# A change to a kernel

A Trainium2 kernel in raw Bass. Each change is traced through the code before it is run; then its result is given, and at the end why.

## The inputs

From the reference program:

~~~python
D_MODEL = 1024
BATCH = 1
SEQ = 256
DEPTH = 2
CTX_LEN = 256
GRID_W = 64
N_MIXERS = 2
N_HEADS = 8
HEAD_DIM = 64
V_DIM = 2 * HEAD_DIM
QK_WIDTH = N_HEADS * 2 * HEAD_DIM
V_WIDTH = N_HEADS * V_DIM
ROPE_THETA = 10000.0
ROPE_PAIRS = HEAD_DIM // 4
N_FOURIER_GROUPS = 4
FOURIER_GROUP = D_MODEL // N_FOURIER_GROUPS
D_FF = 2816
N_MOD = 9
Q_BLOCK = 128
EPS = 1e-6
N_ATTN_LAYERS = (DEPTH + N_MIXERS - 1) // N_MIXERS
N_FOURIER_LAYERS = DEPTH // N_MIXERS
DEPTH_2 = 1
CHUNK = 64
SB_BLOCK = 128
SB_HEADS = 8
SB_HEAD_DIM = 64
SB_WIDTH = SB_HEADS * SB_HEAD_DIM
RET_HEADS = 8
RET_QK_DIM = 64
RET_V_DIM = 128
RET_QK_WIDTH = RET_HEADS * RET_QK_DIM
RET_V_WIDTH = RET_HEADS * RET_V_DIM
IN_COLS = 3 * SB_WIDTH + 2 * RET_QK_WIDTH + 2 * RET_V_WIDTH
N_BRANCHES = 2
ROPE_BASE = 10000.0
N_GROUPS = 4
EXPERTS_PER_GROUP = 4
N_EXPERTS = N_GROUPS * EXPERTS_PER_GROUP
TOP_K_IN_GROUP = 2
D_FF_EXPERT = 512
_drawn_inputs = setup_inputs
def setup_inputs(seed=0):
    out = dict(first_inputs(seed))
    for name, value in second_inputs(seed + 1).items():
        if name != "x":
            out[name + "_2"] = value
    return out
def setup_inputs(seed=0):
    import zlib
    import numpy as np
    out = dict(_drawn_inputs(seed))
    spreads = {}
    factors = {'attn_q_g': 3.68,
     'attn_k_g': 4.026,
     'attn_lam_q1': 3.816,
     'attn_lam_k1': 5.071,
     'attn_lam_q2': 3.929,
     'attn_lam_k2': 8.0,
     'norm_mix_g_2': 2.679,
     'b_gate_2': 6.304,
     'ret_norm_g_2': 5.062,
     'norm_ffn_g_2': 3.184,
     'b_group_router_2': 4.149,
     'b_expert_router_2': 4.061,
     'norm_final_g_2': 2.841}
    for name, (base, spread) in spreads.items():
        noise = np.random.default_rng([zlib.crc32(name.encode()), seed]).standard_normal(out[name].shape)
        drawn = base * np.exp(spread * noise) if base else spread * noise
        out[name] = __import__('jax').numpy.asarray(drawn.astype(out[name].dtype))
    for name, factor in factors.items():
        out[name] = (out[name] * factor).astype(out[name].dtype)
    return out
~~~

## The kernel

This version passes the check below. Parts that the changes do not touch are left out, as marked.

~~~python
from contextlib import ExitStack
import numpy as np
import concourse.bass as bass
from concourse import mybir
F32 = mybir.dt.float32
F32R = mybir.dt.float32r
ALU = mybir.AluOpType
ACT = mybir.ActivationFunctionType
AX_X = mybir.AxisListType.X
P = 128
D = 1024
KD = D // P
SEQ = 256
CTX = 256
BOTH = SEQ + CTX
X_COLS = slice(CTX, BOTH)
D_FF = 2816
N_MOD = 9
EPS = 1e-6
U = 4
HEADS = 8
LAM_INIT = 0.2
THIRDS = (8, 8, 6)
MOD_W = 256
MOD_UNITS = N_MOD * D // MOD_W
MOD_NEED = 2 * D // MOD_W
MOD_FIRST = 3 * D // MOD_W
# ... lines 28 to 34 left out
ROW_BATCH = 4
QUAD_LAG = 6
QUADS = MOD_JOBS // ROW_TILES
GATE_ROWS_AT = {3: 8, 4: 9, 6: 10, 7: 11}
BATCH_COPY_AT = {7: 2, 19: 3, 35: 4, 51: 5, 63: 6}
BATCH_TURN_AT = {10: 2, 22: 3, 38: 4, 54: 5, 66: 6}
# ... lines 41 to 46 stand in the diff
EXP_FF = 512
BIG = 1e30
SLOTS = 5 * P
SLOTS_FIRST = 2 * P
# ... lines 51 to 61 left out
EARLY_HEADS = 6
# ... lines 63 to 101 left out
def make_constants():
    c = np.zeros((P, N_CONST), np.float32)
    def put(name, a):
        at, n = CONST[name]
# ... lines 106 to 116 left out
        for dst in range(P):
# ... lines 118 to 121 left out
    before = (i[:, None] < i[None, :]).astype(np.float32)
# ... lines 123 to 134 left out
    pos = np.where((j < 32)[:, None], (t // 64)[None, :], (t % 64)[None, :]).astype(np.float32)
    ang = (pos * freq16[j % 16][:, None]).astype(np.float32)
    put("cosA", np.cos(ang.astype(np.float64)))
    put("sinA", np.sin(ang.astype(np.float64)))
    freq32 = (np.float32(10000.0) ** (-(np.arange(32, dtype=np.float32)) / 32)).astype(np.float32)
    ang = (t[None, :].astype(np.float32) * freq32[i % 32][:, None]).astype(np.float32)
    put("cosB", np.cos(ang.astype(np.float64)))
    put("sinB", np.sin(ang.astype(np.float64)))
    gamma = 1.0 - 2.0 ** (-5.0 - np.arange(HEADS, dtype=np.float64))
# ... lines 144 to 152 stand in the diff
    rows = np.concatenate([np.arange(SLOTS), np.arange(4), 256 + P * np.arange(4), np.arange(3) , [0]])
# ... lines 154 to 164 stand in the diff
        table[name] = (r, rounds, nk)
        r += rounds
    return table
def stream():
    def ffn(name):
        for t, size in enumerate(THIRDS):
            yield f"{name}.up{t}", 2 * size // U, KD
            yield f"{name}.down{t}", KD // U, size
    yield from ffn("l0f1")
# ... lines 174 to 192 left out
def build(nc, t, out):
    ph = phases()
# ... lines 195 to 198 left out
    with ExitStack() as ctx:
# ... lines 200 to 214 left out
        xs = sb("xs", KD * BOTH)
# ... lines 216 to 224 left out
        modc = sb("modc", 3 * 72)
# ... lines 226 to 233 left out
        sq = sb("sq", 2 * BOTH)
        sqsum = sb("sqsum", BOTH)
        rs = sb("rs", BOTH)
        rv_at = place[0]
        rv_ = sb("rv_", BOTH)
        rstd = sb("rstd", BOTH)
# ... lines 240 to 243 left out
        hhi = sb("hhi", KD * BOTH, F32R)
        hlo = sb("hlo", KD * BOTH, F32R)
# ... lines 246 to 265 left out
        A = At(region)
        QKW = SEQ + BOTH
# ... lines 268 to 285 left out
        oT = sb("oT", HEADS * SEQ, at=A.at)
        A.at += 4 * HEADS * SEQ
# ... lines 288 to 296 stand in the diff
        sbv = A("sbv", 2 * 512)
        rq = A("rq", 4 * SEQ)
        rk = A("rk", 4 * SEQ)
        rvt = A("rvt", 2 * D)
# ... lines 301 to 308 left out
        A = At(region)
# ... lines 310 to 327 left out
        ps = ctx.enter_context(nc.psum_tensor("ps", [P, 8 * 512], F32))
        def bank(b, n=512, first=0, parts=slice(0, P)):
            return ps[parts, 512 * b + first:512 * b + first + n]
# ... lines 331 to 335 left out
        evacuated = sem("evacuated")
# ... lines 337 to 350 left out
        sq_ready = sem("sq_ready")
        sq_used = sem("sq_used")
        sq_summed = sem("sq_summed")
        f_ready = sem("f_ready")
        var_ready = sem("var_ready")
        rstd_ready = sem("rstd_ready")
# ... lines 357 to 409 left out
        def y_done(p):
# ... lines 411 to 421 left out
        def const(name, cols_=None):
            at, n = CONST[name]
            return cst[:, at:at + (n if cols_ is None else cols_)]
# ... lines 425 to 433 left out
        def row_unit(m):
# ... lines 435 to 437 left out
            dst = mod_early[4 + j] if j < 4 else modw[:, (j - 4) * KD * MOD_W:(j - 3) * KD * MOD_W]
            return 1, MOD_UNITS - MOD_LATE + j, dst, slot_landed[j], 32
        def chunk(x, c, width=None, part=slice(0, BOTH)):
            width = width or (NORM_W if x is nhi or x is nlo else BOTH)
            w = (part.stop if part.stop is not None else width) - (part.start or 0)
            return x[:, bass.ds(c * width + (part.start or 0), w)]
# ... lines 444 to 465 left out
        FOURIER_NORM = 4
        LATE_HIDDEN = sum(THIRDS)
# ... lines 468 to 474 stand in the diff
            at = 72 * c + 24 * s
            return modc[:, at:at + KD].unsqueeze(2).to_broadcast([P, KD, SHIFT_COLS])
        S = {}
# ... lines 478 to 481 left out
        for name in ("in_lam", "v_done", "qk_summed", "in_dft", "in_dec0", "in_dec1", "in_router", "router_scaled",
# ... lines 483 to 515 left out
        def _(sp):
# ... lines 517 to 570 left out
            def ffn(name, w_gu, w_d, mods=False):
                at = 0
                for th, size in enumerate(THIRDS):
                    r0, rounds, _ = ph[f"{name}.up{th}"]
                    cuts = MOD_CUTS[th] if mods else (0, rounds)
                    for i0, i1 in zip(cuts, cuts[1:]):
                        if r0 + i0 == 0:
                            continue
                        def up(i):
                            for u in range(U):
                                slab(i + r0, u, KD, cols_of(w_gu, 2 * i + (at + u // 2 + (D_FF // P if u % 2 else 0))))
                                if mods:
                                    mod_load(i + r0, u, r0 + i0)
                        if i1 - i0 > 1:
                            with sp.Fori(i0, i1) as i:
                                up(i)
                        else:
                            up(i0)
                    r0, rounds, _ = ph[f"{name}.down{th}"]
                    for i in range(rounds):
                        for u in range(U):
                            c = U * i + u
                            slab(r0 + i, u, size, k128(w_d[at * P:(at + size) * P, :])[:, :, c * P:(c + 1) * P])
                            if mods:
                                mod_load(r0 + i, u, r0 + i)
                    at += size
# ... lines 597 to 606 left out
            def late_units(js):
                for j in js:
                    if j == 4:
                        sp.wait_ge(mod_jobs, MOD_JOBS)
                    l, m, dst, landed_, _ = row_unit(MOD_FIRST + j)
                    mod_unit(l, m, dst[:, :], landed_)
            sp.wait_ge(slab_done, U * ph["l0f1.down2"][0])
# ... lines 614 to 622 left out
            sp.wait_ge(evacuated, 4 * ph["k"][0])
            sp.wait_ge(mod_first_done, len(BATCH_BANK))
            for i, name in enumerate(("attn_lam_q1", "attn_lam_k1", "attn_lam_q2", "attn_lam_k2")):
                sp.dma_start(lamv[:, 64 * i:64 * i + 64], t[name][0:1, :].to_broadcast([P, 64])).then_inc(S["in_lam"], 16)
            sp.dma_start(half_rows[:, :], t["half_rows"]).then_inc(S["in_lam"], 16)
            plain("v", w, 2 * KD)
            plain("wo", t["attn_w_o"][0], 0)
            ffn("l0f2", t["ffn2_w_gu"][0], t["ffn2_w_d"][0])
            sp.wait_ge(evacuated, 4 * ph["l0f2.up0"][0])
# ... lines 632 to 637 stand in the diff
                plain(name, w, c0)
            def decay_load(h):
                if h >= 2:
# ... lines 641 to 648 left out
            sp.wait_ge(evacuated, 4 * ph["sbq"][0])
# ... lines 650 to 653 left out
            sp.dma_start(rbias[:, 0:4], t["b_group_router_2"][0:1, :].to_broadcast([P, 4])).then_inc(S["in_router"], 16)
            sp.dma_start(rbias[:, 4:20], t["b_expert_router_2"][0:1, :].to_broadcast([P, 16])).then_inc(S["in_router"], 16)
# ... lines 656 to 662 left out
            sp.dma_start(gfin[:, :], t["norm_final_g_2"].rearrange("(a n) -> a n", a=1).to_broadcast([P, D])).then_inc(S["in_router"], 16)
# ... lines 664 to 686 left out
        def _(act):
# ... lines 688 to 733 left out
            def row_copy(batch):
# ... lines 735 to 740 left out
                nc.scalar.activation(row_buffer(batch), bank(BATCH_BANK[batch], MOD_W), ACT.Copy).then_inc(mod_rows_copied, 1)
            def hidden_pair(r, p, T, j, split0, split1):
# ... lines 743 to 745 left out
                act.wait_ge(evacuated, U * r + 2 * p + 2)
                nc.scalar.activation(chunk(hhi, j, part=tok(T)), hf[:, p * BOTH:p * BOTH + T], ACT.Copy).then_inc(hhi_ready, 1)
# ... lines 748 to 753 stand in the diff
            def hidden_pair_late(r, p, h, j, split0, split1):
                act.wait_ge(evacuated, U * r + 2 * p + 2)
                nc.scalar.activation(sg[:, p * BOTH:p * BOTH + SEQ], nt[:, p * BOTH:p * BOTH + SEQ], ACT.Silu, bias=bcol[:, 2 * p:2 * p + 1]).then_inc(sg_ready, 1)
                split0()
                act.wait_ge(f_ready, h + 1)
                nc.scalar.activation(chunk(hhi, j, part=X_COLS), hf[:, p * BOTH:p * BOTH + SEQ], ACT.Copy).then_inc(hhi_ready, 1)
                split1()
            h_at = [0]
            def ffn(name, T, squares=None, mods=False, late=None):
                for th, size in enumerate(THIRDS):
                    key = f"{name}.up{th}"
                    r0, rounds, nk = ph[key]
                    def up(i, last):
                        n_k = next_nk(key) if last else nk
                        for p in range(2):
                            def split(u):
                                split_hi(i + (r0 + 1), u, n_k)
                                if mods:
                                    mod_scale(i + r0, u, r0)
                            if T == SEQ:
                                hidden_pair_late(i + r0, p, 2 * i + (h_at[0] + p), 2 * i + p, lambda: split(2 * p), lambda: split(2 * p + 1))
                                continue
                            hidden_pair(i + r0, p, T, 2 * i + p, lambda: split(2 * p), lambda: split(2 * p + 1))
                            if mods and U * (r0 + i) + 2 * p + 1 in BATCH_COPY_AT:
                                row_copy(BATCH_COPY_AT[U * (r0 + i) + 2 * p + 1])
                    if mods:
                        for i in range(rounds):
                            up(i, i == rounds - 1)
                    else:
                        run(act, rounds, up)
                    if T == SEQ:
                        h_at[0] += size
                    plain(f"{name}.down{th}", squares=squares if th == len(THIRDS) - 1 else None,
                          mods=0 if mods and th < len(THIRDS) - 1 else None, late=late if th == len(THIRDS) - 1 else None,
                          side=(lambda c: row_copy(BATCH_COPY_AT[U * ph[f"{name}.down{th}"][0] + c])
                                if U * ph[f"{name}.down{th}"][0] + c in BATCH_COPY_AT else None) if mods else None)
            def square(s, T, k, after):
                if after:
                    act.wait_ge(evacuated, after)
                if k == 1 and s:
                    act.wait_ge(sq_summed, s)
                if k >= 2:
                    act.wait_ge(sq_used, (KD - 1) * s + k - 1)
                nc.scalar.activation(sq[:, (k % 2) * BOTH:(k % 2) * BOTH + T], chunk(xs, k, part=tok(T)), ACT.Square).then_inc(sq_ready, 1)
# ... lines 798 to 820 stand in the diff
                return s, lambda k: acol[:, 24 * c + 8 * part + k:24 * c + 8 * part + k + 1], (c, part)
            act.dma_start(cst[:, 0:N_CONST_FIRST], t["consts"][:, 0:N_CONST_FIRST]).then_inc(in_const, 16)
            for dst, src in vector_rows():
                act.dma_start(dst, src).then_inc(in_vec, 16)
# ... lines 825 to 839 left out
            def first_hi(k):
                if k == 0:
                    act.wait_ge(first_gain, 1)
                src = x_rstd[k // 4][:, k % 4 * BOTH:(k % 4 + 1) * BOTH]
                for c in range(2):
                    at = CTX * (1 - c)
                    ins = nc.scalar.activation(chunk(nhi, k, part=slice(at, at + SEQ)), src[:, at:at + SEQ], ACT.Identity,
                                               bias=modc[:, 72 * c + k:72 * c + k + 1], scale=acol[:, 24 * c + k:24 * c + k + 1])
# ... lines 848 to 857 left out
            def qk_square(n):
# ... lines 859 to 862 left out
                if n < HEADS:
                    src, dst = qk[:, h * QKW + SEQ:(h + 1) * QKW], sq[:, (h % 2) * BOTH:(h % 2 + 1) * BOTH]
                else:
                    src, dst = qk[:, h * QKW:h * QKW + SEQ], sq[:, (h % 2) * BOTH:(h % 2) * BOTH + SEQ]
# ... lines 867 to 880 left out
            def keep_v(c, half):
# ... lines 882 to 885 left out
                dst = vv[:, 2 * half * D:2 * (half + 1) * D].rearrange("p (t n) -> p t n", t=2)[:, :, c * 2 * P:(c + 1) * 2 * P]
# ... lines 887 to 893 left out
            def exps(n):
# ... lines 895 to 897 left out
                for c in range(2):
                    ti = 2 * (n % 2) + c
                    nc.scalar.activation(ee[:, ti * BOTH:(ti + 1) * BOTH], bank(4 + ti), ACT.Exp, bias=mx[:, ti:ti + 1],
                                         scale=0.125, accum_out=rsum[:, ti:ti + 1]).then_inc(S["exp_done"], 1)
            def turned_copy(n):
# ... lines 903 to 906 left out
                dst = aTs[h % 2][:, :].rearrange("p (k n) -> p k n", k=4)[:, :, q * P:(q + 1) * P]
# ... lines 908 to 914 left out
            def o_hi(h):
                act.wait_ge(S["on_full"], h + 1)
                nc.scalar.activation(chunk(nhi, h, part=slice(0, SEQ)), oT[:, h * SEQ:(h + 1) * SEQ], ACT.Copy).then_inc(S["on_hi"], 1)
            last = 2 * HEADS - 1
# ... lines 919 to 938 left out
                o_hi(h)
            plain("wo", squares=(2, SEQ), late=mod_late(2, 0, 2))
# ... lines 941 to 954 stand in the diff
            norm_root(6, SEQ)
            def rows_hi(k):
                act.wait_ge(nt_ready, scaled_before(6) + k + 1)
                nc.scalar.activation(chunk(nhi, k, part=slice(0, SEQ)), nt[:, (k % 2) * BOTH:(k % 2) * BOTH + SEQ], ACT.Copy).then_inc(nhi_ready, 1)
            plain("sbq", side=rows_hi)
            plain("sbk", side=lambda c: rows_hi(U + c))
            def beside(T):
                for c in range(4):
                    if T == SBO_AT[c]:
                        act.wait_ge(S["sbo_done"], c + 1)
                        nc.scalar.activation(chunk(nhi, c, part=X_COLS), bank(6, SEQ), ACT.Copy).then_inc(S["sb_hi"], 1)
                for c in range(4):
                    if T == Z_AT[c]:
# ... lines 968 to 972 left out
                        nc.scalar.activation(wk(0), wk(1), ACT.Ln, bias=const("ones", 1)).then_inc(S["sp_done"], 1)
# ... lines 974 to 1019 left out
            def gather_hi(k, first):
                act.wait_ge(S["g_ps"], (0 if first else KD) + k + 1)
                src = bank(k, SEQ) if first else bank(4 + k % 4, SLOTS - SLOTS_FIRST)
                at = k * SLOTS + (0 if first else SLOTS_FIRST)
                nc.scalar.activation(xghi[:, at:at + (SLOTS_FIRST if first else SLOTS - SLOTS_FIRST)], src, ACT.Copy,
                                     scale=col("norm_ffn", k)).then_inc(S["g_hi"], 1)
# ... lines 1026 to 1095 left out
        def _(dve):
# ... lines 1097 to 1140 left out
            def late_lo(late, k):
                s, gain, set_ = late
# ... lines 1143 to 1151 left out
            def late_split(name):
                r0, rounds, _ = ph[name]
                split_lo(r0 + rounds, U - 1, next_nk(name))
# ... lines 1155 to 1233 left out
            def ffn(name, T, gate, squares, mods=False, late=None):
                for th, size in enumerate(THIRDS):
                    key = f"{name}.up{th}"
                    r0, rounds, nk = ph[key]
                    def up(i, last):
                        n_k = next_nk(key) if last else nk
                        for p in range(2):
                            def split(u):
                                split_lo(i + (r0 + 1), u, n_k)
                                if mods:
                                    mod_job(i + r0, u)
                            if T == SEQ:
                                hidden_pair_late(i + r0, p, 2 * i + (h_at[0] + p), 2 * i + p, lambda: split(2 * p), lambda: split(2 * p + 1))
                                continue
                            hidden_pair(i + r0, p, T, 2 * i + (h_at[0] + p), 2 * i + p, lambda: split(2 * p), lambda: split(2 * p + 1))
                    if mods:
                        for i in range(rounds):
                            up(i, i == rounds - 1)
                    else:
                        run(dve, rounds, up)
                    h_at[0] += size
                    if mods and th == 0:
                        first_gates()
                    plain(f"{name}.down{th}", add_to_x(T, gate), mods=0 if mods and th < len(THIRDS) - 1 else None,
                          squares=(squares, T) if th == len(THIRDS) - 1 else None, late=late if th == len(THIRDS) - 1 else None,
                          side=layer_columns if mods and th == 1 else None)
# ... lines 1260 to 1272 left out
            def add_to_x(T, gate):
                def evac(u, c):
                    g = gate(c)
                    for i, (col_, at) in enumerate(zip(g, (T - SEQ, 0))):
                        x = chunk(xs, c, part=slice(BOTH - T + at, BOTH - T + at + SEQ))
                        ins = v.scalar_tensor_tensor(out=x, in0=bank(u, SEQ, at), scalar=col_, in1=x, op0=ALU.mult, op1=ALU.add)
                    ins.then_inc(evacuated, 1)
# ... lines 1280 to 1291 stand in the diff
                    for b, at in zip(shift(k), (T - SEQ, 0)):
                        part = slice(BOTH - T + at, BOTH - T + at + SEQ)
                        f = nt[:, (k % 2) * BOTH + at:(k % 2) * BOTH + at + SEQ]
                        ins = v.scalar_tensor_tensor(out=chunk(nlo, k, part=part), in0=f, scalar=b,
# ... lines 1296 to 1314 stand in the diff
                return lambda k: [acol[:, 24 * c + 8 * s + k:24 * c + 8 * s + k + 1] for c in sets]
            def mod_shift(sets, s):
                return lambda k: [modc[:, 72 * c + 24 * s + k:72 * c + 24 * s + k + 1] for c in sets]
# ... lines 1318 to 1321 left out
            def take_mod(sets, l, b0, b1, last=True):
                for i, (k, cond) in enumerate(sets):
                    ins = v.tensor_tensor(modc[:, 72 * k + b0:72 * k + b1], modps[:, 72 * l + b0:72 * l + b1, cond],
# ... lines 1325 to 1348 left out
            for i in range(8):
                dve.wait_ge(x_rows_turned, i + 1)
                half, tc = i % 2, i // 2
                dst = xs[:, :].rearrange("p (k n) -> p k n", k=KD)[:, 4 * half:4 * half + 4, tc * P:(tc + 1) * P]
# ... lines 1353 to 1368 left out
            def first_scale(k):
                src = x_rstd[k // 4][:, k % 4 * BOTH:(k % 4 + 1) * BOTH]
# ... lines 1371 to 1375 left out
            def first_lo(k):
                dve.wait_ge(nhi_ready, k + 1)
                dve.wait_ge(nt_ready, k + 1)
                v.tensor_tensor(chunk(nlo, k, part=slice(0, BOTH)), nt[:, (k % 2) * BOTH:(k % 2 + 1) * BOTH],
                                chunk(nhi, k, part=slice(0, BOTH)).bitcast(F32), ALU.subtract).then_inc(nlo_ready, 1)
# ... lines 1381 to 1393 left out
                gate_cols(XC, 0)
            ffn("l0f1", BOTH, gates_of((0, 1), 0), 1, mods=True)
# ... lines 1396 to 1404 stand in the diff
                return evac
            plain("k", keep(lambda c: qk[:, bass.ds(c * QKW + SEQ, BOTH)], BOTH))
# ... lines 1407 to 1415 left out
            def qk_inverse(i):
                x = slice(0, BOTH) if i == 0 else slice(BOTH, QKW)
                dve.wait_ge(S["qk_summed"], HEADS * (i + 1))
                v.tensor_scalar(tq[0:2 * HEADS, x], bank(5 - i, BOTH if i == 0 else SEQ, parts=slice(0, 2 * HEADS)), 1.0 / 64, EPS, ALU.mult, ALU.add).then_inc(S["qk_var"], 1)
# ... lines 1420 to 1485 left out
            def o_inverse(i):
                x = slice(i * SEQ, (i + 1) * SEQ)
                sums = bank(4, SEQ, SEQ, parts=slice(0, HEADS)) if i else bank(2, SEQ, SEQ, parts=slice(0, HEADS))
# ... lines 1489 to 1499 left out
            last = 2 * HEADS - 1
# ... lines 1501 to 1532 left out
            plain("wo", add_to_x(SEQ, gates_of((0,), 1)), squares=(2, SEQ), late=mod_late(2, 0, 2))
            late_norm(mod_late(2, 0, 2), "wo")
            dve.wait_ge(rstd_ready, 3)
# ... lines 1536 to 1547 stand in the diff
            mix_late = (6, lambda k: col("norm_mix", k), None)
            ffn("l1f2", SEQ, gates_of((2,), 2), 6, late=mix_late)
            late_norm(mix_late, "l1f2.down2")
            dve.wait_ge(rstd_ready, 7)
            def rows_lo(k):
                dve.wait_ge(nhi_ready, splits_before(7) + k + 1)
                v.tensor_tensor(chunk(nlo, k, part=slice(0, SEQ)), nt[:, (k % 2) * BOTH:(k % 2) * BOTH + SEQ],
                                chunk(nhi, k, part=slice(0, SEQ)).bitcast(F32), ALU.subtract).then_inc(nlo_ready, 1)
            def rows_norm(k):
                if k >= 2:
                    dve.wait_ge(nlo_ready, splits_before(7) + k - 1)
                v.scalar_tensor_tensor(out=nt[:, (k % 2) * BOTH:(k % 2) * BOTH + SEQ], in0=chunk(xs, k, part=X_COLS), scalar=col("norm_mix", k),
                                       in1=rstd[:, 0:SEQ], op0=ALU.mult, op1=ALU.mult).then_inc(nt_ready, 1)
                if k:
                    rows_lo(k - 1)
            def scaled_chunks_of(x):
                def evac(u, c):
                    v.tensor_tensor(x[:, c * SEQ:(c + 1) * SEQ], bank(u, SEQ), rstd[:, 0:SEQ], ALU.mult).then_inc(evacuated, 1)
# ... lines 1566 to 1568 left out
            def rows_of(x, width):
                def evac(p, c):
                    dst = x[:, :].rearrange("p (t n) -> p t n", t=2)[:, :, c * 2 * P:(c + 1) * 2 * P]
                    v.tensor_copy(dst, bank(2 * p).rearrange("p (t n) -> p t n", t=2)).then_inc(evacuated, 2)
# ... lines 1573 to 1699 left out
                link(v.scalar_tensor_tensor(out=l3[:, h], in0=bank(6 + h, 20), scalar=tn("rstd", 2)[:, h:h + 1], in1=rbias[:, :], op0=ALU.mult, op1=ALU.add))
# ... lines 1701 to 1713 left out
            link(v.tensor_scalar(tn("late", 3), slot_row("three"), cm, 4.0, ALU.add, ALU.is_ge))
            v.tensor_tensor(order[:, 1:4], tn("late", 3), slot_row("three"), ALU.add).then_inc(S["rt_order"], 1)
# ... lines 1716 to 1757 left out
            v.tensor_copy(w5[:, :, 4:5], tn2("rstd", 1))
# ... lines 1759 to 1821 left out
                v.scalar_tensor_tensor(out=out_t[:, h * D:(h + 1) * D], in0=x_tok[:, h * D:(h + 1) * D], scalar=tn("rstd", 2)[:, h:h + 1],
                                       in1=gfin[:, :], op0=ALU.mult, op1=ALU.mult).then_inc(S["fin_out"], 1)
        @block.tensor
        def _(pe):
# ... lines 1826 to 1950 left out
            def ffn(name, T, norm, mods=False, squares=None):
                n_up, part_up = (N_COLS_LATE, X_SHIFT) if T == SEQ else (T, tok(T))
                for th, size in enumerate(THIRDS):
                    r0, rounds, nk = ph[f"{name}.up{th}"]
                    def up(i, first=False):
                        for u in range(U):
                            start = isinstance(i, int) and r0 + i == 0
                            if first and u < 2:
                                if u == 0:
                                    first_pair(r0, nk, n_up, nhi, nlo, part_up, late(norm) if T == SEQ else normed(norm), start)
                            else:
                                slab(i + r0, u, nk, n_up, nhi, nlo, part_up, start)
                            if mods:
                                row_steps(U * (r0 + i) + u)
                    if mods:
                        for i in range(rounds):
                            up(i, th == i == 0)
                    elif th == 0:
                        up(0, True)
                        rounds_of(1, rounds, up)
                    else:
                        rounds_of(0, rounds, up)
                    r0, rounds, nk = ph[f"{name}.down{th}"]
                    for i in range(rounds):
                        for u in range(U):
                            c = U * i + u
                            if c < 2:
                                if c == 0:
                                    first_pair(r0, nk, T, hhi, hlo, tok(T), lambda k: pe.wait_ge(hlo_ready, h_at[0] + k + 1))
                            else:
                                slab(r0 + i, u, nk, T, hhi, hlo, tok(T))
                            if mods:
                                row_steps(U * (r0 + i) + u)
                    h_at[0] += size
                if squares:
                    norm_sum(*squares)
# ... lines 1987 to 2064 left out
            def qk_head(h):
# ... lines 2066 to 2073 left out
                rows = half_rows[:, h * P:(h + 1) * P]
# ... lines 2075 to 2129 left out
            def o_sum(h):
                pe.wait_ge(S["on_sq"], h + 1)
                first, last = (0, EARLY_HEADS - 1) if h < EARLY_HEADS else (EARLY_HEADS, HEADS - 1)
# ... lines 2133 to 2188 left out
            for k in range(EARLY_HEADS, HEADS):
                wo_pair(0, k)
            for k in range(4, HEADS):
# ... lines 2192 to 2228 stand in the diff
            plain("sbk")
            def pair_scores(o, k_, q_, j, c):
                s = slice(64 * j, 64 * j + 64)
                pe.matmul(bank(o, SEQ), k_[s, c * SEQ:c * SEQ + P], q_[s, c * SEQ:(c + 1) * SEQ], start=True, stop=True)
                return pe.matmul(bank(o, P, SEQ), k_[s, c * SEQ + P:(c + 1) * SEQ], q_[s, c * SEQ + P:(c + 1) * SEQ], start=True, stop=True)
            def beside(T):
                for c in range(4):
                    if T == SBO_AT[c]:
                        pe.wait_ge(S["lk_done"], 2 * c + 2)
                        if c == 0:
                            pe.wait_ge(evacuated, U * ph["rk"][0])
# ... lines 2240 to 2246 left out
                for c in range(4):
                    if T == Z_AT[c]:
                        if c == 0:
                            pe.wait_ge(evacuated, U * ph["rq"][0])
# ... lines 2251 to 2454 left out
_INS = ["x", "c", "ctx", "c_ctx", "norm_g", "w_mod", "b_mod", "ffn1_w_gu", "ffn1_w_d", "ffn2_w_gu", "ffn2_w_d",
        "attn_w_qkv", "attn_w_o", "attn_q_g", "attn_k_g", "attn_lam_q1", "attn_lam_k1", "attn_lam_q2", "attn_lam_k2",
        "attn_sub_g", "fourier_w", "norm_mix_g_2", "w_in_2", "w_gate_2", "b_gate_2", "w_sb_out_2", "w_ret_out_2",
        "ret_norm_g_2", "w_out_2", "norm_ffn_g_2", "w_group_router_2", "b_group_router_2", "w_expert_router_2",
        "b_expert_router_2", "w_exp_gate_2", "w_exp_up_2", "w_exp_down_2", "norm_final_g_2"]
def kernel(**inputs):
    import numpy as _np
    import concourse.bacc as _bacc
    from concourse import mybir as _mybir
    from concourse.bass_utils import run_bass_kernel_spmd as _run
# ... lines 2465 to 2471 stand in the diff
        arrays[f"const_{name}"] = a
        tensors[name] = nc.dram_tensor(f"const_{name}", a.shape, _mybir.dt.float32, kind="ExternalInput").ap()
    out = nc.dram_tensor("out_0", (1, SEQ, D), _mybir.dt.float32, kind="ExternalOutput").ap()
# ... lines 2475 to 2477 left out
~~~

## The check

Each version is built for the chip and then run in the instruction-level simulator with its race detector on. The run must end, and the outputs must be finite and agree with the reference within bounds. A version can fail by a data race, a semaphore race, a deadlock, NaN or inf, wrong values, a read of memory that it has not written, or a refusal by the build. The simulator fills memory that was never written with NaN and refuses most reads of bytes that still belong to an earlier tile. The race detector takes semaphore waits and drains, with what follows from them, as order. Queue order serves between TensorE's matmuls and transposes, except in the row-tile case below; on another engine it does not order a compute instruction's write after an earlier compute instruction's read, whatever the distance. It also counts as data races, when nothing orders them, two engines on one PSUM bank and 32-partition quadrant, reads included; two matmuls from different row tiles of one tiling mode into one bank and quadrant; and two Pool instructions in which different Q7 cores both read or both write the same 16 partitions, the cores being counted from each operand's start partition. A wait on an engine's compute instruction covers its earlier compute instructions. Most reads of SBUF or PSUM bytes last written under another tensor's name are refused, padding included.

## Change 1, to the kernel above

~~~diff
--- before.py
+++ after.py
@@ -41,6 +41,10 @@
 BATCH_BANK = (5, 6, 5, 6, 6, 6, 6, 5, 6)
 FIRST_QUADS = 3
 LATE_ROWS = 7
+FOURIER_GROUPS = 4
+FREQ = tuple(range(1, P)) + (0,)
+SPEC_W = 2 * P + 2
+N_DFT = 2 * SPEC_W + 4 * SPEC_W
 N_EXPERTS = 16
 N_GROUPS = 4
 IN_GROUP = 4
@@ -144,9 +148,14 @@
     s, tt = np.arange(SEQ)[:, None], np.arange(SEQ)[None, :]
     dec = np.where(tt // 64 >= s // 64, 1.0, 0.0)[None] * gamma[:, None, None] ** np.abs(tt - s)[None]
     decay = np.concatenate([dec[:, :P, :], dec[:, P:, P:]], axis=2).transpose(1, 0, 2)
-    a = 2 * np.pi * (np.outer(np.arange(256), np.arange(256)) % 256) / 256
-    dft_d = (np.concatenate([np.cos(a), np.sin(a)], 1) / 16).reshape(2, P, 512).transpose(1, 0, 2)
-    dft_n = (np.stack([np.cos(a), -np.sin(a)], 1) / 16).reshape(2, P, 512).transpose(1, 0, 2)
+    def angles(x, y):
+        return 2 * np.pi * (np.outer(x, y) % 256) / 256
+    n = np.arange(256)
+    a = angles(n, np.array(FREQ))
+    dft_d = np.concatenate([np.cos(a), np.sin(a), np.cos(angles(n, np.array([P]))), np.zeros((256, 1))], 1) / 16
+    a = angles(n, np.arange(SPEC_W))
+    dft_n = np.concatenate([np.cos(a), -np.sin(a)], 1) / 16
+    dft = np.concatenate([x.reshape(2, P, -1).transpose(1, 0, 2).reshape(P, -1) for x in (dft_d, dft_n)], 1)
     sel = np.zeros((HEADS, HEADS, P))
     for e in range(HEADS):
         sel[e, e] = 1.0
@@ -154,11 +163,14 @@
     return {
         "consts": c,
         "decay": np.ascontiguousarray(decay.reshape(P, HEADS * DEC_W), np.float32),
-        "dft": np.ascontiguousarray(np.concatenate([dft_d.reshape(P, 1024), dft_n.reshape(P, 1024)], 1), np.float32),
+        "dft": np.ascontiguousarray(dft, np.float32),
         "half_rows": np.ascontiguousarray(halves.transpose(2, 1, 0).reshape(2 * HEADS, HEADS * P), np.float32),
         "head_rows": np.ascontiguousarray(sel.reshape(HEADS, HEADS * P), np.float32),
         "slot_rows": np.ascontiguousarray(np.tile(rows, (P, 1)), np.float32),
     }
+def fourier_rows():
+    rows = [256 * g + k for g in range(FOURIER_GROUPS) for k in FREQ]
+    return rows + [256 * g + 256 - (k or P) for g in range(FOURIER_GROUPS) for k in FREQ]
 def phases():
     table, r = {}, 0
     for name, rounds, nk in stream():
@@ -288,9 +300,12 @@
         assert A.at <= 229344 - 32
         A = At(region)
         A.at = modw_at
-        dft = A("dft", 2048)
+        dft = A("dft", N_DFT)
         xf = A("xf", KD * SEQ)
-        yt = A("yt", 2 * 4 * 512)
+        yt = A("yt", 2 * FOURIER_GROUPS * SPEC_W)
+        shift16 = A("shift16", 2 * KD)
+        edge_hi = A("edge_hi", SEQ, F32R, parts=FOURIER_GROUPS)
+        edge_lo = A("edge_lo", SEQ, F32R, parts=FOURIER_GROUPS)
         A = At(region)
         sbq = A("sbq", 4 * SEQ)
         sbk = A("sbk", 4 * SEQ)
@@ -468,7 +483,20 @@
         def splits_before(s):
             return KD * (s - (1 if s > FOURIER_NORM else 0))
         def scaled_before(s):
-            return KD * {0: 0, 1: 1, FOURIER_NORM: 2, 6: 3}[s]
+            return KD * {0: 0, 1: 1, 6: 2}[s]
+        SPEC_BANK = ((5, 6), (7, 4), (0, 1), (2, 3))
+        FREQ_BANK = (5, 6, 7, 4)
+        EDGE_BANK = 3
+        def spectrum(g, tc):
+            return yt[:, (2 * g + tc) * SPEC_W:(2 * g + tc + 1) * SPEC_W]
+        def edge_rows(x):
+            return x[P - 1:P, :].rearrange("p (k n) -> p k n", k=KD)[:, FOURIER_GROUPS:, X_COLS]
+        def frequencies(x, g):
+            at = g * BOTH + CTX
+            return x[:, at:at + SEQ + 1]
+        def turned_tokens(x, g):
+            at = g * BOTH + CTX
+            return x[0:P - 1, at + SEQ:at:-1]
         def shifts(x):
             return x[:, :].rearrange("p (k n) -> p k n", k=KD)[:, :, BOTH:BOTH + SHIFT_COLS]
         def shift_of(c, s):
@@ -632,6 +660,9 @@
             sp.dma_start(dft[:, :], t["dft"]).then_inc(S["in_dft"], 16)
             ffn("l1f1", t["ffn1_w_gu"][1], t["ffn1_w_d"][1])
             plain("fourier", t["fourier_w"][0], 0)
+            sp.wait_ge(S["y_copied"], FOURIER_GROUPS + 2)
+            for dst, src in ((hhi, edge_hi), (hlo, edge_lo)):
+                sp.dma_start(edge_rows(dst).bitcast(F32), src[:, :].bitcast(F32)).then_inc(S["in_dft"], 16)
             ffn("l1f2", t["ffn2_w_gu"][1], t["ffn2_w_d"][1])
             w = t["w_in_2"][0]
             for name, c0 in (("sbq", 0), ("sbk", 4), ("rq", 12), ("sbv", 8), ("rk", 16), ("rv", 20)):
@@ -748,6 +779,9 @@
                 split1()
             def late_hi(late, k):
                 s, gain, set_ = late
+                if s == FOURIER_NORM:
+                    nc.scalar.activation(xf[:, k * SEQ:(k + 1) * SEQ], chunk(xs, k, part=X_COLS), ACT.Copy, scale=gain(k)).then_inc(S["xf_ready"], 1)
+                    return
                 if k == 0 and set_ is not None:
                     nc.scalar.activation(shifts(nhi), shift_of(*set_), ACT.Copy)
                 nc.scalar.activation(chunk(nhi, k, part=X_COLS), chunk(xs, k, part=X_COLS), ACT.Copy, scale=gain(k)).then_inc(nhi_ready, 1)
@@ -798,23 +832,16 @@
             def norm_root(s, T):
                 act.wait_ge(var_ready, 2 * s + 2)
                 nc.scalar.activation(rstd[:, 0:T], rv_[:, 0:T], ACT.Sqrt).then_inc(rstd_ready, 1)
-            def norm_hi(s, T, shift, full=None, between=None):
+            def norm_hi(s, T, shift, between=None):
                 for k in range(KD):
                     if between:
                         between(k)
                     act.wait_ge(nt_ready, scaled_before(s) + k + 1)
                     src = nt[:, (k % 2) * BOTH:(k % 2) * BOTH + T]
-                    if full is not None:
-                        nc.scalar.activation(full[:, k * SEQ:(k + 1) * SEQ], src, ACT.Identity, bias=shift(k)[0]).then_inc(S["xf_ready"], 1)
-                        if s == FOURIER_NORM:
-                            continue
                     halves = list(zip(shift(k), (T - SEQ, 0)))
                     for b, at in halves:
                         ins = nc.scalar.activation(chunk(nhi, k, part=slice(BOTH - T + at, BOTH - T + at + SEQ)), src[:, at:at + SEQ], ACT.Identity, bias=b)
                     ins.then_inc(nhi_ready, 1)
-            def norm(s, T, shift, full=None):
-                norm_root(s, T)
-                norm_hi(s, T, shift, full)
             def mod_shift(sets, s):
                 return lambda k: [modc[:, 72 * c + 24 * s + k:72 * c + 24 * s + k + 1] for c in sets]
             def mod_late(s, c, part):
@@ -941,14 +968,23 @@
             norm_root(2, SEQ)
             ffn("l0f2", SEQ, squares=(3, SEQ), late=mod_late(3, 2, 0))
             norm_root(3, SEQ)
-            ffn("l1f1", SEQ, squares=(4, SEQ))
-            norm(4, SEQ, mod_shift((2,), 1), full=xf)
-            for i in range(8):
-                act.wait_ge(S["y_done"], i + 1)
-                nc.scalar.activation(yt[:, 512 * i:512 * i + 512], bank(i % 4), ACT.Copy).then_inc(S["y_copied"], 1)
-            for c in range(KD):
-                act.wait_ge(S["f_done"], c + 1)
-                nc.scalar.activation(chunk(hhi, c, part=X_COLS), bank(4 + c % 4, SEQ), ACT.Copy).then_inc(S["f_hi"], 1)
+            ffn("l1f1", SEQ, squares=(4, SEQ), late=mod_late(FOURIER_NORM, 2, 1))
+            norm_root(FOURIER_NORM, 2)
+            act.wait_ge(rstd_ready, FOURIER_NORM + 1)
+            for g in range(FOURIER_GROUPS):
+                act.wait_ge(S["y_done"], 2 * g + 1)
+                nc.scalar.activation(spectrum(g, 0), bank(SPEC_BANK[g][0], SPEC_W), ACT.Copy, scale=rstd[:, 0:1]).then_inc(S["y_copied"], 1)
+            def freq_hi(g, n):
+                act.wait_ge(S["f_done"], n)
+                nc.scalar.activation(frequencies(hhi, g), bank(FREQ_BANK[g], SEQ + 1), ACT.Copy).then_inc(S["f_hi"], 1)
+                act.wait_ge(S["f_hi"], 2 * g + 1)
+                nc.scalar.activation(chunk(hhi, FOURIER_GROUPS + g, part=X_COLS)[0:P - 1], turned_tokens(hhi, g), ACT.Copy).then_inc(S["f_hi"], 1)
+            freq_hi(0, 1)
+            freq_hi(1, 2)
+            act.wait_ge(S["f_done"], 3)
+            nc.scalar.activation(edge_hi[:, :], bank(EDGE_BANK, SEQ, 0, slice(0, FOURIER_GROUPS)), ACT.Copy).then_inc(S["y_copied"], 1)
+            freq_hi(2, 4)
+            freq_hi(3, 5)
             plain("fourier", squares=(5, SEQ), late=mod_late(5, 2, 2))
             norm_root(5, SEQ)
             ffn("l1f2", SEQ, squares=(6, SEQ), late=(6, lambda k: col("norm_mix", k), None))
@@ -1280,12 +1316,12 @@
                 return evac
             def gates_of(sets, s):
                 return lambda c: [gcol[:, bass.ds(24 * k + 8 * s + c, 1)] for k in sets]
-            def norm_var(s, T):
+            def norm_var(s, T, sums=None):
                 dve.wait_ge(sq_summed, s + 1)
-                v.tensor_scalar(rs[:, 0:T], bank(4, T), 1.0 / D, EPS, ALU.mult, ALU.add).then_inc(var_ready, 1)
+                v.tensor_scalar(rs[:, 0:T], bank(4, T) if sums is None else sums, 1.0 / D, EPS, ALU.mult, ALU.add).then_inc(var_ready, 1)
                 dve.wait_ge(var_ready, 2 * s + 1)
                 v.reciprocal(rv_[:, 0:T], rs[:, 0:T]).then_inc(var_ready, 1)
-            def norm_apply(s, T, gain, shift, split=True):
+            def norm_apply(s, T, gain, shift):
                 dve.wait_ge(rstd_ready, s + 1)
                 def lo_of(k):
                     dve.wait_ge(nhi_ready, splits_before(s) + k + 1)
@@ -1296,19 +1332,16 @@
                                                      in1=chunk(nhi, k, part=part).bitcast(F32), op0=ALU.add, op1=ALU.subtract)
                     ins.then_inc(nlo_ready, 1)
                 for k in range(KD):
-                    if k >= 2 and split:
+                    if k >= 2:
                         dve.wait_ge(nlo_ready, splits_before(s) + k - 1)
-                    elif k >= 2:
-                        dve.wait_ge(S["xf_ready"], k - 1)
                     for a, at in zip(gain(k), (T - SEQ, 0)):
                         ins = v.scalar_tensor_tensor(out=nt[:, (k % 2) * BOTH + at:(k % 2) * BOTH + at + SEQ],
                                                      in0=chunk(xs, k, part=slice(BOTH - T + at, BOTH - T + at + SEQ)), scalar=a,
                                                      in1=rstd[:, at:at + SEQ], op0=ALU.mult, op1=ALU.mult)
                     ins.then_inc(nt_ready, 1)
-                    if k and split:
+                    if k:
                         lo_of(k - 1)
-                if split:
-                    lo_of(KD - 1)
+                lo_of(KD - 1)
             def mod_late(s, c, part):
                 return s, lambda k: acol[:, 24 * c + 8 * part + k:24 * c + 8 * part + k + 1], (c, part)
             def mod_gain(sets, s):
@@ -1396,9 +1429,6 @@
             norm_var(1, BOTH)
             norm_apply(1, BOTH, mod_gain((0, 1), 1), mod_shift((0, 1), 1))
             late_split("l0f1.down2")
-            def norm(s, T, gain, shift, split=True):
-                norm_var(s, T)
-                norm_apply(s, T, gain, shift, split)
             def keep(dst_of, width):
                 def evac(u, c):
                     v.tensor_copy(dst_of(c), bank(u, width)).then_inc(evacuated, 1)
@@ -1536,12 +1566,26 @@
             ffn("l0f2", SEQ, gates_of((0,), 2), 3, late=mod_late(3, 2, 0))
             late_norm(mod_late(3, 2, 0), "l0f2.down2")
             dve.wait_ge(rstd_ready, 4)
+            v.tensor_scalar(shift16[:, :].rearrange("p (k n) -> p k n", k=KD), modc[:, 168:168 + KD].unsqueeze(2).to_broadcast([P, KD, 2]), 16.0, None, ALU.mult)
             ffn("l1f1", SEQ, gates_of((2,), 0), 4)
-            norm(4, SEQ, mod_gain((2,), 1), mod_shift((2,), 1), split=False)
-            late_split("l1f1.down2")
-            for c in range(KD):
-                dve.wait_ge(S["f_hi"], c + 1)
-                v.tensor_tensor(chunk(hlo, c, part=X_COLS), bank(4 + c % 4, SEQ), chunk(hhi, c, part=X_COLS).bitcast(F32), ALU.subtract).then_inc(S["f_lo"], 1)
+            norm_var(FOURIER_NORM, 2, bank(4, 2, 510))
+            dve.wait_ge(rstd_ready, FOURIER_NORM + 1)
+            for g in range(FOURIER_GROUPS):
+                dve.wait_ge(S["y_done"], 2 * g + 2)
+                v.tensor_scalar(spectrum(g, 1), bank(SPEC_BANK[g][1], SPEC_W), rstd[:, 1:2], None, ALU.mult).then_inc(S["f_lo"], 1)
+                if g == 1:
+                    late_split("l1f1.down2")
+            def freq_lo(g):
+                dve.wait_ge(S["f_hi"], 2 * g + 1)
+                v.tensor_tensor(frequencies(hlo, g), bank(FREQ_BANK[g], SEQ + 1), frequencies(hhi, g).bitcast(F32), ALU.subtract).then_inc(S["f_lo"], 1)
+                dve.wait_ge(S["f_lo"], FOURIER_GROUPS + 2 * g + 1)
+                v.tensor_copy(chunk(hlo, FOURIER_GROUPS + g, part=X_COLS)[0:P - 1], turned_tokens(hlo, g)).then_inc(S["f_lo"], 1)
+            freq_lo(0)
+            freq_lo(1)
+            dve.wait_ge(S["y_copied"], FOURIER_GROUPS + 1)
+            v.tensor_tensor(edge_lo[:, :], bank(EDGE_BANK, SEQ, 0, slice(0, FOURIER_GROUPS)), edge_hi[:, :].bitcast(F32), ALU.subtract).then_inc(S["y_copied"], 1)
+            freq_lo(2)
+            freq_lo(3)
             plain("fourier", add_to_x(SEQ, gates_of((2,), 1)), squares=(5, SEQ), late=mod_late(5, 2, 2))
             late_norm(mod_late(5, 2, 2), "fourier")
             dve.wait_ge(rstd_ready, 6)
@@ -2192,37 +2236,65 @@
                 wo_pair(2, k)
             plain("wo", first=1, part=slice(0, SEQ))
             ffn("l0f2", SEQ, 2)
-            ffn("l1f1", SEQ, 3, squares=(4, SEQ))
-            pe.wait_ge(S["in_dft"], 16)
-            pe.wait_ge(evacuated, U * ph["fourier"][0])
-            for g in range(4):
+            ffn("l1f1", SEQ, 3)
+            def over_width(g):
                 pe.wait_ge(S["xf_ready"], 2 * g + 2)
                 for tc in range(2):
-                    i = 2 * g + tc
-                    if i >= 4:
-                        pe.wait_ge(S["y_copied"], i - 3)
                     for k in range(2):
                         at = (2 * g + k) * SEQ + tc * P
-                        ins = pe.matmul(bank(i % 4), xf[:, at:at + P], dft[:, 512 * k:512 * k + 512], start=(k == 0), stop=(k == 1))
+                        ins = pe.matmul(bank(SPEC_BANK[g][tc], SPEC_W), xf[:, at:at + P], dft[:, SPEC_W * k:SPEC_W * (k + 1)], start=(k == 0), stop=(k == 1))
                     ins.then_inc(S["y_done"], 1)
-            def over_tokens(c):
-                if c >= 4:
-                    pe.wait_ge(S["f_lo"], c - 3)
-                pe.wait_ge(S["y_copied"], 2 * (c // 2) + 2)
-                for j in range(4):
-                    tc, sine = j // 2, j % 2
-                    at = (2 * (c // 2) + tc) * 512 + SEQ * sine + (c % 2) * P
-                    ins = pe.matmul(bank(4 + c % 4, SEQ), yt[:, at:at + P], dft[:, 1024 + 512 * tc + SEQ * sine:1024 + 512 * tc + SEQ * (sine + 1)],
-                                    start=(j == 0), stop=(j == 3))
+            def token_sums():
+                pe.wait_ge(sq_ready, KD * (FOURIER_NORM + 1))
+                pe.wait_ge(sq_used, (KD - 1) * (FOURIER_NORM + 1))
+                for tc in range(2):
+                    o, last = bank(4, 1, 510 + tc), (KD - 1) % 2 * BOTH + tc * P
+                    pe.matmul(o, sqsum[:, tc * P:(tc + 1) * P], const("ones", 1), start=True, stop=False)
+                    ins = pe.matmul(o, sq[:, last:last + P], const("ones", 1), start=False, stop=True)
+                ins.then_inc(sq_summed, 1)
+            def token_waves(tc, sine, n):
+                at = 2 * SPEC_W + (2 * tc + sine) * SPEC_W
+                return dft[:, at:at + n]
+            def over_tokens(g):
+                pe.wait_ge(S["y_copied"], g + 1)
+                pe.wait_ge(S["f_lo"], g + 1)
+                o = bank(FREQ_BANK[g], SPEC_W)
+                for tc in range(2):
+                    for sine in range(2):
+                        pe.matmul(o, spectrum(g, tc)[:, sine * P:(sine + 1) * P], token_waves(tc, sine, SPEC_W), start=(tc == sine == 0), stop=False)
+                for k in range(2):
+                    c = 2 * g + k
+                    ins = pe.matmul(o[:, 0:SEQ + 1:SEQ], dft[:, SPEC_W * k:SPEC_W * k + P], shift16[:, 2 * c:2 * c + 2], start=False, stop=(k == 1))
                 ins.then_inc(S["f_done"], 1)
-            for c in range(4):
-                over_tokens(c)
+            def edges():
+                pe.wait_ge(S["y_copied"], FOURIER_GROUPS)
+                pe.wait_ge(S["f_lo"], FOURIER_GROUPS)
+                o = bank(EDGE_BANK, SEQ, 0, slice(0, FOURIER_GROUPS))
+                for tc in range(2):
+                    pe.matmul(o, yt[:, tc * SPEC_W + 2 * P::2 * SPEC_W], token_waves(tc, 0, SEQ), start=(tc == 0), stop=False)
+                for k in range(2):
+                    at = SPEC_W * k + 2 * P
+                    ins = pe.matmul(o[:, 0:1], shift16[:, 2 * k::4], dft[:, at:at + 1], start=False, stop=(k == 1))
+                ins.then_inc(S["f_done"], 1)
+            pe.wait_ge(S["in_dft"], 16)
+            pe.wait_ge(evacuated, U * ph["fourier"][0] - 2)
+            over_width(0)
+            over_width(1)
+            token_sums()
+            over_width(2)
+            pe.wait_ge(evacuated, U * ph["fourier"][0])
+            over_width(3)
+            over_tokens(0)
+            over_tokens(1)
+            edges()
+            over_tokens(2)
+            over_tokens(3)
             def f_chunk(k):
-                if k == 0:
-                    pe.wait_ge(S["y_copied"], KD)
-                if k + 4 < KD:
-                    over_tokens(k + 4)
-                pe.wait_ge(S["f_lo"], k + 1)
+                if k == FOURIER_GROUPS:
+                    pe.wait_ge(S["in_dft"], 48)
+                g, turned = k % FOURIER_GROUPS, k // FOURIER_GROUPS
+                pe.wait_ge(S["f_hi"], 2 * g + 1 + turned)
+                pe.wait_ge(S["f_lo"], FOURIER_GROUPS + 2 * g + 1 + turned)
             plain("fourier", xh=hhi, xl=hlo, chunk_ready=f_chunk)
             ffn("l1f2", SEQ, 5)
             plain("sbq", chunk_ready=late(6))
@@ -2465,7 +2537,7 @@
     nc = _bacc.Bacc("TRN2", target_bir_lowering=False, num_devices=1)
     arrays, tensors = {}, {}
     for name in _INS:
-        a = _np.ascontiguousarray(inputs[name])
+        a = _np.ascontiguousarray(inputs[name][:, fourier_rows()] if name == "fourier_w" else inputs[name])
         arrays[f"in_{name}"] = a
         tensors[name] = nc.dram_tensor(f"in_{name}", a.shape, _mybir.dt.from_np(a.dtype), kind="ExternalInput").ap()
     for name, a in make_constants().items():
~~~

### Trace

1. Hunks in order.
- Constants: `SPEC_W` = 258, `N_DFT` = 1548, `FREQ` = 1..127, 0.
- `dft` rebuilt: 2×258 width waves, then 4×258 token waves. `fourier_rows()` permutes `fourier_w` rows.
- SBUF: `yt` 2064 columns; new `shift16`, `edge_hi`, `edge_lo`.
- `scaled_before(6)` 24→16; `SPEC_BANK`, `FREQ_BANK`, `EDGE_BANK` = 3; views `spectrum`, `edge_rows`, `frequencies`, `turned_tokens`.
- SP: waits `y_copied` ≥ 6, two DMAs into partition 127 of `hhi`/`hlo`, `in_dft` +32.
- ACT: `late_hi` writes `xf` for norm 4; `norm` removed; spectrum copies, `freq_hi`, `edge_hi`.
- DVE: `shift16` write, `norm_var` on bank 4 columns 510:512, spectrum scaling, `freq_lo`, `edge_lo`.
- PE: `squares=(4, SEQ)` removed; `over_width`, `token_sums`, `over_tokens`, `edges`, new `f_chunk`.

2. Shapes and counts. `dft` holds 516 + 1032 = 1548 columns. The last `token_waves(1,1,258)` starts at 516 + 774 = 1290 and ends at 1548. `yt[:, 256::516]` gives 256, 772, 1288, 1804; for tc = 1, 514 to 2062, below 2064: four columns each. `shift16[:, 2::4]` gives 2, 6, 10, 14. `modc[168:176]` equals `72*2 + 24*1`, the old shift. The DVE `norm_apply(4)` and its 8 `nt_ready` increments are gone, so 16 for s = 6 agrees. `late_hi` returns before `nhi_ready`, matching `splits_before`. Final counts: `y_done` 8, `y_copied` 4+1+1 = 6, `f_done` 5, `f_hi` 8, `f_lo` 12, `in_dft` 48. Every wait value is reachable.

3. Shared `y_copied`: can a wait be met two ways? Increments 1–4 are ACT spectra, 5 is `edge_hi`. The DVE increment follows `dve.wait_ge(S["y_copied"], FOURIER_GROUPS + 1)`, so it can only be 6. The sequence is fixed. For `in_dft`, 16 comes from the `dft` load; the edge DMAs sit behind `y_copied` ≥ 6, long after PE passed 16, and 48 needs both complete.

4. Bank 4 has three new users. `token_sums` writes columns 510 and 511; `over_width(1)` has written 0:258 for tc = 1 earlier in PE order. `start=True` clears the written-bits of the bank, not data, and that group is already complete, so its values stay. The tc = 0 sum group finishes before the tc = 1 `start`. DVE reads 510:512 after `sq_summed` ≥ 5, which is incremented by the last `token_sums` matmul and so covers `over_width(0)` and `(1)`. The next PE write to bank 4 is `over_tokens(3)`, behind `f_lo` ≥ 4, after the DVE read of `spectrum(1,1)` (`f_lo` 2). No overlap.

5. Banks 0–3 against the last evacuations of `l1f1.down2`. `evacuated ≥ U*r − 2` covers slabs u = 0, 1 of the last round, banks 0 and 1, used by `over_width(2)`. Banks 2, 3 wait for the full count before `over_width(3)`. Whether banks 5–7 are free at `over_width(0)` rests on lines left out.

6. `FREQ_BANK` reuse. `over_tokens(0)` writes bank 5, read earlier by ACT g = 0: `y_copied` ≥ 1 closes it. g = 1 writes bank 6, read by DVE g = 0: `f_lo` ≥ 2 covers it. g = 2 writes bank 7, read by ACT g = 1: `y_copied` ≥ 3. `edges` writes bank 3, read by DVE g = 3: `f_lo` ≥ 4. In each frequency bank DVE reads after `f_hi` ≥ 2g+1, the ACT read; the second ACT instruction reads SBUF only. For bank 3, DVE follows `y_copied` ≥ 5.

7. The extra column. `frequencies(x, g)` covers g·512+256 to g·512+512 inclusive, so the last column is column 0 of chunk g+1. For g = 3 it is 2048, while chunk 4's `X_COLS` are 2304:2560. No collision with the turned copies. `turned_tokens` runs from at+256 down to at+1, 256 elements, all written; `f_hi` ≥ 2g+1 and `f_lo` ≥ 4+2g+1 order the same-engine reads (g = 0: 1 and 5; g = 3: 7 and 11). Earlier PE reads of `hhi`/`hlo` precede the matmul behind `f_done`.

8. Edge DMAs write partition 127, chunks 4–7; the engine copies write partitions 0:127 of those chunks, disjoint bytes. `y_copied` ≥ 6 covers both sources. PE reads them from k = 4 after `in_dft` ≥ 48. Both sides are bitcast to F32, so the HWDGE copy does not cast. Whether a plain fp32 DMA into an F32R matmul operand is accepted, the Trainium skill does not say. Position: `plain("fourier")` loads are issued before the wait, and `y_copied` 6 depends on none of the `l1f2` loads; the `l1f2` first slabs are needed only for splits late in `fourier`. No cycle in the printed lines.

9. `shift16`: written on DVE with no increment. PE reads it in `over_tokens(0)` after `f_lo` ≥ 1, a later DVE instruction, and a wait covers earlier ones. Its bytes lie from `modw_at` on, beside `dft` and `yt`; what overlapped there before `l1f1` is in lines left out. The write follows `rstd_ready` ≥ 4, after `l0f2`. `hhi`/`hlo` are allocated outside these bytes.

10. `xf` and `rstd`. `late_hi` is called from ACT `plain`, whose waits on `evacuated` are left out; the same hook reads the same `xs` chunk for other norms. ACT `norm_root(4, 2)` writes `rstd[:, 0:2]` after `var_ready` ≥ 10, which follows all DVE work of `l1f1`; ACT waits `rstd_ready` ≥ 5 before using it as scale, as does DVE. `rs`/`rv_` overwrite follows `sq_summed` ≥ 5. The next `rstd` write, `norm_root(5)`, follows the `fourier` phase, which waited on `f_hi` and `f_lo`. DVE `ffn("l1f1")` still passes its squares argument 4, so its phase-end split stays deferred; `late_split` at g == 1 replaces it. Deadlock question: `token_sums` needs `sq_ready` ≥ 40 and `sq_used` ≥ 35, produced inside the down2 phase on ACT and DVE; `y_done` 1–4 precede it. DVE g = 2 needs `y_done` 6, with `xf_ready` 6 from ACT's `plain`. No dependence back on `late_split` is visible; `split_lo`'s wait for ACT's `split_hi` is left out.

11. Values. With per-token scale r: Y = r·(xf·[cos|sin]); F[k,m] = ΣYc·cos − ΣYs·sin, over 16·16. Symmetry F[256−k, m] = F[k, 256−m]; turned column j reads m = 256−j, with m = 256 computed. Rows 0..126 hold k = 1..127, mapped to weight rows 256−k; row 127 of turned chunks holds k = 128, from the edge, matching `256 - (k or P)`. The shift term: Σ over 256 tokens /16 = 16 at m ≡ 0 only, so columns 0 and 256 receive `dft_cos`ᵀ·16·shift; the sine part sums against −sin(0) = 0. The strided output `0:257:256` accumulates on columns whose bits the group set. Edge: column 256 of the spectrum is cos(πd), the sine part vanishes; its shift goes to column 0 only of 256. Token sums put tokens on partitions, column tc, matching `rstd[:, tc]`.

12. Weighing. No printed line leaves a race, miscount or algebra error. The open risks are builder acceptance of the one-partition F32 DMA into F32R `hhi`/`hlo`, the reversed access pattern, the one-column and strided fp32 matmul outputs, and aliasing of `shift16` in the region. The riskiest new access is the DVE read of bank 4 columns 510:512 beside PE writes, closed by `dve.wait_ge(sq_summed, s + 1)` and by `pe.wait_ge(S["f_lo"], g + 1)`. The forecast is a pass.

Verdict before the run: it passes the check (chance of passing: 66 in 100).

### Result

The version passed the check. It also gave the right result on a Trainium2 chip.

## Why change 1 passed

A near version failed with a data race:

~~~text
PsumBankConflict: PSUM bank conflict (core 0): DVE READ(ps) and the earlier Activation READ(ps) both use PSUM bank 5, partitions 0-31, and nothing orders them: the earlier instruction is Activation instruction #870 and engine DVE is only synchronized with Activation instructions through #869.
Prior Instruction I-3961 : ACT Activation out=[dt.float32r@hhi_75_set+2304:[[4096, 127], [1, 256]]] in=[dt.float32@ps_set+2816:[[4096, 127], [-1, 256]], 0, 1, 0] func=ActivationFunctionType.Copy  update:S[f_hi]++1
[cut]
~~~

From that version to this one:

~~~diff
--- before.py
+++ after.py
@@ -492,7 +492,10 @@
         def edge_rows(x):
             return x[P - 1:P, :].rearrange("p (k n) -> p k n", k=KD)[:, FOURIER_GROUPS:, X_COLS]
-        def turned_tokens(g):
-            b = bank(FREQ_BANK[g], SPEC_W)
-            return b[0:P - 1, SEQ:0:-1]
+        def frequencies(x, g):
+            at = g * BOTH + CTX
+            return x[:, at:at + SEQ + 1]
+        def turned_tokens(x, g):
+            at = g * BOTH + CTX
+            return x[0:P - 1, at + SEQ:at:-1]
         def shifts(x):
             return x[:, :].rearrange("p (k n) -> p k n", k=KD)[:, :, BOTH:BOTH + SHIFT_COLS]
@@ -974,6 +977,7 @@
             def freq_hi(g, n):
                 act.wait_ge(S["f_done"], n)
-                nc.scalar.activation(chunk(hhi, g, part=X_COLS), bank(FREQ_BANK[g], SEQ), ACT.Copy).then_inc(S["f_hi"], 1)
-                nc.scalar.activation(chunk(hhi, FOURIER_GROUPS + g, part=X_COLS)[0:P - 1], turned_tokens(g), ACT.Copy).then_inc(S["f_hi"], 1)
+                nc.scalar.activation(frequencies(hhi, g), bank(FREQ_BANK[g], SEQ + 1), ACT.Copy).then_inc(S["f_hi"], 1)
+                act.wait_ge(S["f_hi"], 2 * g + 1)
+                nc.scalar.activation(chunk(hhi, FOURIER_GROUPS + g, part=X_COLS)[0:P - 1], turned_tokens(hhi, g), ACT.Copy).then_inc(S["f_hi"], 1)
             freq_hi(0, 1)
             freq_hi(1, 2)
@@ -1574,8 +1578,7 @@
             def freq_lo(g):
                 dve.wait_ge(S["f_hi"], 2 * g + 1)
-                v.tensor_tensor(chunk(hlo, g, part=X_COLS), bank(FREQ_BANK[g], SEQ), chunk(hhi, g, part=X_COLS).bitcast(F32), ALU.subtract).then_inc(S["f_lo"], 1)
-                dve.wait_ge(S["f_hi"], 2 * g + 2)
-                k = FOURIER_GROUPS + g
-                v.tensor_tensor(chunk(hlo, k, part=X_COLS)[0:P - 1], turned_tokens(g), chunk(hhi, k, part=X_COLS)[0:P - 1].bitcast(F32), ALU.subtract).then_inc(S["f_lo"], 1)
+                v.tensor_tensor(frequencies(hlo, g), bank(FREQ_BANK[g], SEQ + 1), frequencies(hhi, g).bitcast(F32), ALU.subtract).then_inc(S["f_lo"], 1)
+                dve.wait_ge(S["f_lo"], FOURIER_GROUPS + 2 * g + 1)
+                v.tensor_copy(chunk(hlo, FOURIER_GROUPS + g, part=X_COLS)[0:P - 1], turned_tokens(hlo, g)).then_inc(S["f_lo"], 1)
             freq_lo(0)
             freq_lo(1)
@@ -2290,6 +2293,7 @@
                 if k == FOURIER_GROUPS:
                     pe.wait_ge(S["in_dft"], 48)
-                g = k % FOURIER_GROUPS
-                pe.wait_ge(S["f_lo"], FOURIER_GROUPS + 2 * g + 1 + k // FOURIER_GROUPS)
+                g, turned = k % FOURIER_GROUPS, k // FOURIER_GROUPS
+                pe.wait_ge(S["f_hi"], 2 * g + 1 + turned)
+                pe.wait_ge(S["f_lo"], FOURIER_GROUPS + 2 * g + 1 + turned)
             plain("fourier", xh=hhi, xl=hlo, chunk_ready=f_chunk)
             ffn("l1f2", SEQ, 5)
~~~

The tightest place is `FREQ_BANK`, which ScalarE and VectorE both read. The check counts two engines on one PSUM bank and quadrant as a race, reads included. The Trainium skill, "PSUM — Partial Sum Buffer", measures the same pairing as a collision with wrong data.

In the near version `freq_hi` read the bank twice, the second time through `turned_tokens(g)`. The message names that copy: I-3961 reads `ps_set+2816` (5·512+256, bank 5, step −1) and writes `hhi_75_set+2304` (4·512+256). VectorE had waited only on `dve.wait_ge(S["f_hi"], 2 * g + 1)`, which covers the first copy, likely #869. Its read of bank 5, likely the first `tensor_tensor` of `freq_lo(0)`, was unordered against #870. That version on a chip: not run.

In the passing version `freq_hi` reads the bank once, `bank(FREQ_BANK[g], SEQ + 1)`. The reversed copy takes `turned_tokens(hhi, g)` from SBUF. The same VectorE wait therefore covers the only read of the bank in `freq_hi` (the spectrum copies read banks 5 and 7 earlier). The reversed copies read what their own engine just wrote, behind `act.wait_ge(S["f_hi"], 2 * g + 1)` and `dve.wait_ge(S["f_lo"], FOURIER_GROUPS + 2 * g + 1)`. VectorE no longer waits for `2 * g + 2`, so `pe.wait_ge(S["f_hi"], 2 * g + 1 + turned)` orders TensorE after the reversed `hhi` chunks.

The trace in hindsight. Step 6 decided it: "the second ACT instruction reads SBUF only" closes exactly the conflict the near version hit, and step 7 closed the same-engine reads. Step 12 ranked bank 4 as riskiest, whereas the near failure lay in bank 5. Step 10 mentions the `f_hi` wait of the `fourier` phase, but no step traced that it orders TensorE after the reversed `hhi` chunks. Steps 5, 9 and 10 rested on left-out lines: banks 5–7 being free, aliasing of `shift16`, the waits around `late_hi` and `split_lo`. The build, the clean detector run and the right chip result settle the doubts of step 12: the F32 DMA into F32R, the reversed pattern, the one-column and strided matmul outputs.

To carry over. When ScalarE and VectorE both read one PSUM bank, count every read the first engine makes of it and check that the second engine's wait value covers the last one. When a wait is dropped from one consumer, check that later readers which relied on it get a wait of their own.
